# A change to a kernel

A Trainium2 kernel in Tile. Each change is traced through the code before it is run; then its result is given, and at the end why.

## The inputs

From the reference program:

~~~python
D_MODEL = 2048
BATCH = 1
SEQ = 512
DEPTH = 1
CHUNK = 64
GDN_HEAD_DIM = 128
GDN_WIDTH = D_MODEL // 2
GDN_HEADS = GDN_WIDTH // GDN_HEAD_DIM
SC_WIDTH = D_MODEL - GDN_WIDTH
GDN_CONV = 4
SC_CONV = 3
FFN_CONV = 3
N_MEM = 256
XATTN_HEADS = 4
XATTN_HEAD_DIM = D_MODEL // XATTN_HEADS
D_FF = ((8 * D_MODEL // 3 + 255) // 256) * 256
N_MIX_IN = 4 * GDN_WIDTH + 2 * GDN_HEADS + 3 * SC_WIDTH
EPS = 1e-6
kernel_name = 'hybrid_gdn_shortconv_memxattn_convffn'
_drawn_inputs = setup_inputs
def setup_inputs(seed: int = 0) -> dict:
    key = jax.random.key(seed)
    ks = jax.random.split(key, 24)
    L, D = DEPTH, D_MODEL
    out_scale = (3 * DEPTH) ** -0.5
    def normal(k, shape, std):
        return jax.random.normal(k, shape, jnp.float32) * std
    def gain(k, shape):
        return 1.0 + normal(k, shape, 0.02)
    dt = jnp.exp(jax.random.uniform(ks[6], (L, GDN_HEADS), jnp.float32,
                                    math.log(1e-3), math.log(1e-1)))
    return {
        'x': normal(ks[0], (BATCH, SEQ, D), 1.0),
        'mem': normal(ks[1], (BATCH, N_MEM, D), 1.0),
        'mix_norm': gain(ks[2], (L, D)),
        'w_mix_in': normal(ks[3], (L, D, N_MIX_IN), D ** -0.5),
        'gdn_conv': normal(ks[4], (L, GDN_CONV, 3 * GDN_WIDTH), GDN_CONV ** -0.5),
        'gdn_a_log': jnp.log(jax.random.uniform(ks[5], (L, GDN_HEADS), jnp.float32, 1.0, 16.0)),
        'gdn_dt_bias': dt + jnp.log(-jnp.expm1(-dt)),
        'gdn_out_norm': gain(ks[7], (L, GDN_HEAD_DIM)),
        'sc_conv': normal(ks[8], (L, SC_CONV, SC_WIDTH), SC_CONV ** -0.5),
        'w_mix_out': normal(ks[9], (L, D, D), D ** -0.5 * out_scale),
        'xattn_norm': gain(ks[10], (L, D)),
        'mem_norm': gain(ks[11], (L, D)),
        'w_xq': normal(ks[12], (L, D, D), D ** -0.5),
        'w_xk': normal(ks[13], (L, D, D), D ** -0.5),
        'w_xv': normal(ks[14], (L, D, D), D ** -0.5),
        'w_xo': normal(ks[15], (L, D, D), D ** -0.5 * out_scale),
        'ffn_norm': gain(ks[16], (L, D)),
        'w_ffn_up': normal(ks[17], (L, D, 2 * D_FF), D ** -0.5),
        'ffn_conv': normal(ks[18], (L, FFN_CONV, 2 * D_FF), FFN_CONV ** -0.5),
        'w_ffn_down': normal(ks[19], (L, D_FF, D), D_FF ** -0.5 * out_scale),
        'final_norm': gain(ks[20], (D,)),
    }
def setup_inputs(seed=0):
    import zlib
    import numpy as np
    out = dict(_drawn_inputs(seed))
    spreads = {}
    factors = {'mix_norm': 3.627,
     'gdn_out_norm': 24.706,
     'xattn_norm': 8.0,
     'mem_norm': 8.0,
     'ffn_norm': 21.286,
     'final_norm': 8.252}
    for name, (base, spread) in spreads.items():
        noise = np.random.default_rng([zlib.crc32(name.encode()), seed]).standard_normal(out[name].shape)
        drawn = base * np.exp(spread * noise) if base else spread * noise
        out[name] = __import__('jax').numpy.asarray(drawn.astype(out[name].dtype))
    for name, factor in factors.items():
        out[name] = (out[name] * factor).astype(out[name].dtype)
    return out
~~~

## The kernel

This version passes the check below.

~~~python
from contextlib import ExitStack
import numpy as np
import concourse.bass as bass
import concourse.tile as tile
from concourse import mybir
from concourse._compat import with_exitstack
F32 = mybir.dt.float32
F32R = mybir.dt.float32r
AF = mybir.ActivationFunctionType
ALU = mybir.AluOpType
AX = mybir.AxisListType
P = 128
S = 512
D = 2048
KT = D // P
H = 8
NMEM = 256
XH = 4
XD = D // XH
DFF = 5632
NF = DFF // P
FC = 4
EPS = 1e-6
NEG = -1.0e30
B = 32
NB = P // B
G = 8
CB = B // G
C_MIXN, C_XN, C_MEMN, C_FFNN, C_FINN = 0, 16, 32, 48, 64
C_GCONV = 80
C_SCONV = C_GCONV + 24 * 4
C_FCONV = C_SCONV + 8 * 3
C_GAIN = C_FCONV + 88 * 3
C_ALOG = C_GAIN + 1
C_DTB = C_ALOG + 8
NCOL = C_DTB + 8
M_ID, M_U, M_ADDU, M_STRU, M_BLK = range(5)
NMASK = 5
def masks():
    r = np.arange(P)
    row, col = r[:, None], r[None, :]
    out = np.zeros((P, NMASK, P), np.float32)
    out[:, M_ID] = row == col
    out[:, M_U] = row <= col
    out[:, M_ADDU] = np.where(row <= col, 0.0, NEG)
    out[:, M_STRU] = row < col
    out[:, M_BLK] = row // B == col // B
    return out
def identities():
    out = np.zeros((4 * NB, G, CB, B), np.float32)
    for c in range(B):
        out[:, c // CB, c % CB, c] = 1.0
    return out.reshape(P, CB, B)
@with_exitstack
def trunk(ctx: ExitStack, tc: tile.TileContext, g):
    nc = tc.nc
    cpool = ctx.enter_context(tc.tile_pool(name="cpool", bufs=1))
    tp = ctx.enter_context(tc.tile_pool(name="tp", bufs=66))
    wp = ctx.enter_context(tc.tile_pool(name="wp", bufs=4))
    sp = ctx.enter_context(tc.tile_pool(name="sp", bufs=2))
    psm = ctx.enter_context(tc.tile_pool(name="psm", bufs=3, space=bass.MemoryType.PSUM))
    psg = ctx.enter_context(tc.tile_pool(name="psg", bufs=5, space=bass.MemoryType.PSUM))
    dpool = ctx.enter_context(tc.tile_pool(name="dpool", bufs=1, space=bass.MemoryType.DRAM))
    wk_d = dpool.tile([KT, P, XH * NMEM], F32, tag="wk_d", name="wk_d")
    mo_d = dpool.tile([2 * XH, P, D], F32, tag="mo_d", name="mo_d")
    x1_d = dpool.tile([KT, P, S], F32, tag="x1_d", name="x1_d")
    nd_d = [dpool.tile([4, NB, B, B], F32, tag=f"nd_d{i}", name=f"nd_d{i}") for i in range(2)]
    xd_d = [dpool.tile([4, NB, B, B], F32, tag=f"xd_d{i}", name=f"xd_d{i}") for i in range(2)]
    y_d = dpool.tile([H, P, S], F32, tag="y_d", name="y_d")
    gc_d = dpool.tile([4, H, P], F32, tag="gc_d", name="gc_d")
    uid = [0]
    def nm(s):
        uid[0] += 1
        return f"{s}_{uid[0]}"
    def T(s, dt=F32):
        return tp.tile([P, S], dt, tag="t", name=nm(s))
    def PM(s="pm"):
        return psm.tile([P, S], F32, tag="pm", name=nm(s))
    def PG(s="pg"):
        return psg.tile([P, S], F32, tag="pg", name=nm(s))
    def v4(ap):
        return ap.rearrange("p (j c) -> p j c", j=4)
    def f(ap):
        return ap.bitcast(F32)
    def bc(ap, n):
        return ap.unsqueeze(2).broadcast_to([P, ap.shape[1], n])
    cols = cpool.tile([P, NCOL], F32, tag="cols", name="cols")
    nc.sync.dma_start(cols, g["cols"])
    mk = cpool.tile([P, NMASK, P], F32, tag="mk", name="mk")
    ones = cpool.tile([P, P], F32, tag="ones", name="ones")
    nc.vector.memset(ones, 1.0)
    def col(c, n=1):
        return cols[:, c : c + n]
    def mrep(i):
        return mk[:, i : i + 1, :].broadcast_to([P, 4, P])
    cst = cpool.tile([P, 4], F32, tag="cst", name="cst")
    nc.vector.memset(cst[:, 0:1], EPS)
    nc.scalar.copy(cst[:, 2:3], cst[:, 0:1])
    nc.vector.memset(cst[:, 1:2], 128.0 * EPS * 4.0 * EPS)
    hgain = cpool.tile([P, 1], F32, tag="hgain", name="hgain")
    nc.vector.tensor_scalar(hgain, col(C_GAIN), 0.5, None, op0=ALU.mult)
    def wpiece(src):
        st = wp.tile([P, 1024], F32, tag="wst", name=nm("wst"), bufs=3)
        shape = list(src.shape)
        stv = st
        if len(shape) == 3:
            stv = st.rearrange("p (a b) -> p a b", a=shape[1])
        nc.sync.dma_start(stv, src)
        hi = wp.tile([P, 1024], F32R, tag="whi", name=nm("whi"))
        lo = wp.tile([P, 1024], F32R, tag="wlo", name=nm("wlo"))
        nc.scalar.copy(hi, st)
        nc.vector.tensor_tensor(lo, st, f(hi), op=ALU.subtract)
        return hi, lo
    def split(t, s):
        th, tl = T(s + "h", F32R), T(s + "l", F32R)
        nc.scalar.copy(th, t)
        nc.vector.tensor_tensor(tl, t, f(th), op=ALU.subtract)
        return th, tl
    def mm3(ps, wh, wl, xh, xl, first, last):
        nc.tensor.matmul(ps, wh, xh, start=first, stop=False)
        nc.tensor.matmul(ps, wh, xl, start=False, stop=False)
        nc.tensor.matmul(ps, wl, xh, start=False, stop=last)
    def proj(src, xs, ps, kt=KT, per=8, ready=None):
        for i in range(kt // per):
            hi, lo = ready[i] if ready else wpiece(src(i))
            for k in range(per):
                kk = i * per + k
                xh, xl = xs[kk]
                mm3(ps, hi[:, k * P : (k + 1) * P], lo[:, k * P : (k + 1) * P], xh, xl, kk == 0, kk == kt - 1)
    clock = [0.0]
    chains = []
    def weave(chain, wait):
        chains.append([chain, clock[0] + wait])
    def tick(cost):
        clock[0] += cost
        for c in list(chains):
            if c[1] <= clock[0]:
                held = next(c[0], None)
                if held is None:
                    chains.remove(c)
                else:
                    clock[0] += held[0]
                    c[1] = clock[0] + held[1]
    tiles = []
    for h in range(H):
        tiles += [4 * h + t for t in range(4)]
    for i in range(8):
        tiles += [32 + t * 8 + i for t in (1, 2, 0)]
    order = [(t, i) for t in tiles for i in range(2)]
    ahead = []
    def wproj(ps, xs):
        for i in range(2):
            while order and len(ahead) < 2:
                ahead.append(wpiece(g["w_mix"][order.pop(0)]))
            hi, lo = ahead.pop(0)
            for k in range(8):
                kk = i * 8 + k
                mm3(ps, hi[:, k * P : (k + 1) * P], lo[:, k * P : (k + 1) * P], *xs[kk], kk == 0, kk == KT - 1)
                tick(0.65)
    def rsqrt(ms, ps, scale, bias):
        n = ms.shape[1]
        def tmp(s2):
            if n >= 256:
                return T(s2)[:, :n]
            return sp.tile([P, n], F32, tag=f"rs{n}{s2}", name=nm(s2))
        y = tmp("rsy")
        nc.scalar.activation(y, ps, AF.Ln, scale=scale, bias=bias)
        nc.scalar.activation(y, y, AF.Exp, scale=-0.5)
        t = tmp("rst")
        nc.vector.tensor_tensor(t, y, y, op=ALU.mult)
        nc.vector.scalar_tensor_tensor(t, t, -0.5, ms, op0=ALU.mult, op1=ALU.mult)
        nc.vector.scalar_tensor_tensor(y, t, 1.5, y, op0=ALU.add, op1=ALU.mult)
        return y
    def rstd(ps, ms):
        nc.vector.tensor_scalar(ms, ps, 1.0 / D, EPS, op0=ALU.mult, op1=ALU.add)
        return rsqrt(ms, ps, 1.0 / D, cst[:, 0:1])
    def rstd_rows(accs):
        n = accs[0].shape[1]
        ps = PM("psn")[:, :n]
        for i, acc in enumerate(accs):
            nc.tensor.matmul(ps, ones, acc, start=i == 0, stop=i == len(accs) - 1)
        return rstd(ps, T("ms")[:, :n])
    def add_squares(acc, x, first):
        if first:
            nc.scalar.activation(acc, x, AF.Square)
        else:
            sq = T("sq")[:, : x.shape[1]]
            nc.scalar.activation(sq, x, AF.Square)
            nc.gpsimd.tensor_tensor(acc, acc, sq, op=ALU.add)
    macc = cpool.tile([P, S], F32, tag="macc", name="macc")
    mws, m2s = [], []
    early = {}
    for i in range(KT // 2):
        m2 = T("mem")
        nc.scalar.dma_start(m2.rearrange("p (k m) -> p k m", k=2), g["mem"][2 * i : 2 * i + 2].rearrange("k p m -> p k m"))
        m2s.append(m2)
    with tc.manual_schedule(engines={mybir.EngineType.Activation, mybir.EngineType.DVE, mybir.EngineType.SP}):
        for i in range(KT // 2):
            if i in (0, 2):
                early[0, i // 2] = wpiece(g["w_xk"][0, i // 2])
            mh, ml = T("mwh", F32R), T("mwl", F32R)
            for k in range(2):
                sl = slice(k * NMEM, (k + 1) * NMEM)
                c = col(C_MEMN + 2 * i + k)
                nc.scalar.activation(mh[:, sl], m2s[i][:, sl], AF.Identity, scale=c)
                nc.vector.scalar_tensor_tensor(ml[:, sl], m2s[i][:, sl], c, f(mh)[:, sl], op0=ALU.mult, op1=ALU.subtract)
                mws.append((mh[:, sl], ml[:, sl]))
    rmem = cpool.tile([P, 2, NMEM], F32, tag="rmem", name="rmem")
    def mem_norm():
        for i in range(KT // 2):
            add_squares(macc, m2s[i], i == 0)
        rmem_t = rstd_rows([macc[:, :NMEM], macc[:, NMEM:]])
        for k in range(2):
            nc.vector.tensor_copy(rmem[:, k, :], rmem_t)
    def mem_proj(w, then=None):
        out = []
        for n2 in range(KT // 2):
            ps = PM("psk")
            for q in range(2):
                first = [early[0, i] for i in range(2)] if then and n2 == 0 and q == 0 else None
                proj(lambda i: w[2 * n2 + q, i], mws, ps[:, q * NMEM : (q + 1) * NMEM], ready=first)
            if then and n2 == 0:
                then()
            t = T("kt")
            nc.vector.tensor_tensor(t.rearrange("p (q m) -> p q m", q=2), ps.rearrange("p (q m) -> p q m", q=2), rmem, op=ALU.mult)
            th, tl = T("kth", F32R), T("ktl", F32R)
            nc.scalar.copy(th, t)
            nc.vector.tensor_tensor(tl, t, f(th), op=ALU.subtract)
            for q in range(2):
                out.append((th[:, q * NMEM : (q + 1) * NMEM], tl[:, q * NMEM : (q + 1) * NMEM]))
        return out
    kts = mem_proj(g["w_xk"], mem_norm)
    nc.sync.dma_start(mk, g["masks"])
    ident = mk[:, M_ID, :]
    idb = cpool.tile([P, CB, B], F32, tag="idb", name="idb")
    nc.sync.dma_start(idb, g["idb"])
    xacc = cpool.tile([P, S], F32, tag="xacc", name="xacc")
    xts = []
    for i in range(KT):
        xt = T("x0")
        nc.gpsimd.dma_start(xt, g["x"][i])
        add_squares(xacc, xt, i == 0)
        xts.append(xt)
        wkt = [T("wka"), T("wkb")]
        for q in range(2):
            hi, lo = wpiece(g["w_xq"][i, q])
            ps = PG("pswk")
            for hh in range(2):
                for k in range(4):
                    kk = (2 * q + hh) * 4 + k
                    kl = hh * 4 + k
                    mm3(ps[:, hh * NMEM : (hh + 1) * NMEM], hi[:, kl * P : (kl + 1) * P], lo[:, kl * P : (kl + 1) * P], kts[kk][0], kts[kk][1], k == 0, k == 3)
            nc.scalar.activation(wkt[q], ps, AF.Identity, scale=col(C_XN + i))
            nc.scalar.dma_start(wk_d[i][:, q * S : (q + 1) * S], wkt[q])
    vts = mem_proj(g["w_xv"])
    NG = 2 * H
    wba = T("wba")[:, : KT * NG].rearrange("p (k n) -> p k n", k=KT)
    nc.sync.dma_start(wba, g["w_ba"])
    wb = T("wbs", F32R).rearrange("p (k n) -> p k n", k=KT)
    nc.scalar.copy(wb[:, :, 0:NG], wba)
    nc.vector.tensor_tensor(wb[:, :, NG:], wba, f(wb[:, :, 0:NG]), op=ALU.subtract)
    r0 = rstd_rows([xacc])
    hs = []
    for hd in range(XH):
        for ng in range(4):
            while len(hs) < min(KT, (hd * 4 + ng + 1) * KT // 13 + 1):
                i = len(hs)
                nc.vector.scalar_tensor_tensor(xts[i], xts[i], col(C_MIXN + i), r0, op0=ALU.mult, op1=ALU.mult)
                hs.append(split(xts[i], "h"))
            pss = [PG("psmo") for _ in range(2)]
            for q in range(2):
                hi, lo = wpiece(g["w_xo"][hd, ng, q])
                for mt in range(2):
                    for k in range(2):
                        kk = q * 2 + k
                        vh, vl = vts[hd * 4 + kk]
                        msl = slice(mt * P, (mt + 1) * P)
                        wsl = slice(k * S, (k + 1) * S)
                        nc.tensor.matmul(pss[mt], vh[:, msl], hi[:, wsl], start=kk == 0, stop=False)
                        nc.tensor.matmul(pss[mt], vh[:, msl], lo[:, wsl], start=False, stop=False)
                        nc.tensor.matmul(pss[mt], vl[:, msl], hi[:, wsl], start=False, stop=kk == 3)
            for mt in range(2):
                mt_t = T("mo")
                nc.scalar.copy(mt_t, pss[mt])
                nc.scalar.dma_start(mo_d[2 * hd + mt][:, ng * S : (ng + 1) * S], mt_t)
    def C32(s):
        return cpool.tile([P, 4, H], F32, tag=s, name=s)
    def rep4(ap):
        return ap.unsqueeze(1).broadcast_to([P, 4, H])
    beta, gr, tmp1 = C32("beta"), C32("gr"), C32("tmp1")
    gc, gl, kd, egl = C32("gc"), C32("gl"), C32("kd"), C32("egl")
    def gates(ps):
        rows = T("rows")[: 4 * H]
        nc.scalar.copy(rows, ps[: 4 * H])
        yield 0, 1.5
        pst = PG("psbt")
        for j in range(4):
            nc.tensor.transpose(pst[:, j * 4 * H : (j + 1) * 4 * H], rows[:, j * P : (j + 1) * P], ident[: 4 * H, : 4 * H])
        bat2 = cpool.tile([P, 4, 4 * H], F32, tag="bat2", name="bat2")
        nc.vector.tensor_copy(bat2, pst[:, : 16 * H].rearrange("p (j n) -> p j n", j=4))
        bat = cpool.tile([P, 4, 2 * H], F32, tag="bat", name="bat")
        nc.vector.tensor_tensor(bat, bat2[:, :, : 2 * H], bat2[:, :, 2 * H :], op=ALU.add)
        nc.scalar.activation(beta, bat[:, :, 0:8], AF.Exp, scale=-1.0)
        nc.vector.tensor_scalar(beta, beta, 1.0, None, op0=ALU.add)
        nc.vector.reciprocal(beta, beta)
        nc.vector.tensor_tensor(gr, bat[:, :, 8:16], rep4(col(C_DTB, 8)), op=ALU.add)
        nc.vector.scalar_tensor_tensor(tmp1, gr, -1.0, gr, op0=ALU.mult, op1=ALU.max)
        nc.scalar.activation(tmp1, tmp1, AF.Exp, scale=-1.0)
        nc.scalar.activation(tmp1, tmp1, AF.Ln, bias=1.0)
        nc.vector.scalar_tensor_tensor(gr, gr, 0.0, tmp1, op0=ALU.max, op1=ALU.add)
        na = cpool.tile([P, H], F32, tag="na", name="na")
        nc.scalar.activation(na, col(C_ALOG, 8), AF.Exp)
        nc.vector.scalar_tensor_tensor(gr, gr, -1.0, rep4(na), op0=ALU.mult, op1=ALU.mult)
        yield 0.9, 8.0
        psc = PG("psgc")
        gr2 = gr.rearrange("p j h -> p (j h)")
        nc.tensor.matmul(psc[:, 0:32], mk[:, M_U, :], gr2, start=True, stop=True)
        nc.tensor.matmul(psc[:, 32:64], ones, gr2, start=True, stop=True)
        nc.vector.tensor_copy(gc.rearrange("p j h -> p (j h)"), psc[:, 0:32])
        nc.vector.tensor_copy(gl.rearrange("p j h -> p (j h)"), psc[:, 32:64])
        nc.vector.tensor_tensor(kd, gl, gc, op=ALU.subtract)
        nc.scalar.activation(kd, kd, AF.Exp)
        nc.scalar.activation(egl, gl, AF.Exp)
        yield 0.9, 1.5
        psg_t = PG("psgt")
        nc.tensor.transpose(psg_t[0:32, 0:P], gc.rearrange("p j h -> p (j h)"), ident)
        gct = cpool.tile([32, P], F32, tag="gct", name="gct")
        nc.scalar.copy(gct, psg_t[0:32, 0:P])
        nc.gpsimd.dma_start(gc_d.rearrange("j h c -> (j h) c"), gct)
        yield 0.2, 0
    psba = PM("psba")
    for k in range(KT):
        nc.tensor.matmul(psba[: 2 * NG], wb[:, k], hs[k][0], start=k == 0, stop=False)
        nc.tensor.matmul(psba[:NG], wb[:, k, 0:NG], hs[k][1], start=False, stop=k == KT - 1)
    weave(gates(psba), 0)
    def conv(ps, acc, c, taps):
        nc.scalar.activation(acc, ps, AF.Identity, scale=col(c + taps - 1))
        for i in range(1, taps):
            nc.vector.scalar_tensor_tensor(acc[:, i:], ps[:, : S - i], col(c + taps - 1 - i), acc[:, i:], op0=ALU.mult, op1=ALU.add)
    ys = [None] * KT
    def qkvz(h):
        out = []
        for t in range(3):
            ps = PM("psq")
            wproj(ps, hs)
            acc = T("cv")
            conv(ps, acc, C_GCONV + (t * 8 + h) * 4, 4)
            th = T("th")
            nc.scalar.activation(th, acc, AF.Tanh, scale=0.5)
            nc.vector.scalar_tensor_tensor(acc, th, 1.0, acc, op0=ALU.add, op1=ALU.mult)
            out.append(acc)
        z = T("z")
        weave(delta(h, *out, z), 6.0)
        ps = PM("psz")
        wproj(ps, hs)
        nc.scalar.activation(z, ps, AF.Tanh, scale=0.5)
        nc.vector.scalar_tensor_tensor(z, z, 1.0, ps, op0=ALU.add, op1=ALU.mult)
    def four(ps, lhs, rhs):
        for j in range(4):
            nc.tensor.matmul(v4(ps)[:, j], lhs(j), rhs(j), start=True, stop=True)
    def delta(h, q, k, v, z):
        q4, k4, v4_ = v4(q), v4(k), v4(v)
        gb = T("gb")
        nc.gpsimd.dma_start(v4(gb), gc_d[:, h, :].unsqueeze(0).broadcast_to([P, 4, P]))
        dt = T("dt")
        for j in range(4):
            nc.vector.scalar_tensor_tensor(v4(dt)[:, j], v4(gb)[:, j], gc[:, j, h : h + 1], mk[:, M_ADDU, :], op0=ALU.subtract, op1=ALU.add)
        nc.scalar.activation(dt, dt, AF.Exp)
        qd, ke = T("qd"), gb
        nc.scalar.activation(ke, gb, AF.Exp)
        nc.gpsimd.tensor_tensor(qd, ke, q, op=ALU.mult)
        nc.gpsimd.tensor_tensor(ke, ke, k, op=ALU.mult)
        dts = T("dts")
        nc.gpsimd.tensor_tensor(v4(dts), v4(dt), mrep(M_STRU), op=ALU.mult)
        pst = PG("pskt")
        for j in range(4):
            nc.tensor.transpose(v4(pst)[:, j], k4[:, j], ident)
        yield 0.5, 0
        ss = sp.tile([P, 4], F32, tag="ss", name=nm("ss"))
        junk = T("junk")
        for j in range(4):
            nc.scalar.activation(v4(junk)[:, j], v4(pst)[:, j], AF.Square, accum_out=ss[:, j : j + 1])
        nc.vector.tensor_scalar(ss, ss, 4.0 * EPS, None, op0=ALU.add)
        bk = sp.tile([P, 4], F32, tag="bk", name=nm("bk"))
        nc.vector.reciprocal(bk, ss)
        nc.vector.tensor_tensor(bk, bk, beta[:, :, h], op=ALU.mult)
        nk = sp.tile([P, 4], F32, tag="nk", name=nm("nk"))
        nc.scalar.activation(nk, ss, AF.Ln, scale=0.25)
        nc.scalar.activation(nk, nk, AF.Exp, scale=0.5)
        kx = T("kx")
        nc.vector.tensor_tensor(v4(kx), v4(pst), bc(kd[:, :, h], P), op=ALU.mult)
        psk = PG("pskk")
        four(psk, lambda j: k4[:, j], lambda j: k4[:, j])
        yield 0.9, 0
        nt = T("nt")
        for j in range(4):
            nc.vector.scalar_tensor_tensor(v4(nt)[:, j], v4(psk)[:, j], bk[:, j : j + 1], v4(dts)[:, j], op0=ALU.mult, op1=ALU.mult)
        psq = PG("pskq")
        four(psq, lambda j: k4[:, j], lambda j: q4[:, j])
        nc.vector.tensor_tensor(dt, psq, dt, op=ALU.mult)
        at = dt
        yield 0.9, 0
        psv = PG("psvt")
        for j in range(4):
            nc.tensor.transpose(v4(psv)[:, j], v4_[:, j], ident)
        nc.vector.tensor_tensor(v4(v), v4(psv), bc(nk, P), op=ALU.mult)
        yield 0.5, 2.5
        nd = T("nd")
        nc.vector.tensor_tensor(v4(nd), v4(nt), mrep(M_BLK), op=ALU.mult)
        ndc = T("ndc")[:, : 4 * B].rearrange("p (j c) -> p j c", j=4)
        nc.vector.tensor_reduce(ndc, v4(nd).rearrange("p j (b c) -> p j c b", c=B), axis=AX.X, op=ALU.add)
        nc.sync.dma_start(nd_d[h % 2].rearrange("j b r c -> (b r) j c"), ndc)
        ab = []
        for i in range(2):
            t = T("ab")
            src = nd_d[h % 2][:, :, i * B // 2 : (i + 1) * B // 2, :].rearrange("j b r c -> (j b) (r c)")
            nc.sync.dma_start(t, src.unsqueeze(1).broadcast_to([4 * NB, G, B * B // 2]))
            ab.append(t.rearrange("p (r c) -> p r c", c=B))
        x = T("xb")[:, : CB * B].rearrange("p (c r) -> p c r", c=CB)
        nc.gpsimd.tensor_copy(x, idb)
        tm = T("tm")
        yield 0, 12.0
        for m in range(B - 1):
            r = B - 1 - m
            t = tm[:, : r * CB].rearrange("p (c i) -> p c i", c=CB)
            am = ab[m // (B // 2)][:, m % (B // 2), m + 1 :].unsqueeze(1).broadcast_to([P, CB, r])
            nc.vector.tensor_tensor(t, am, x[:, :, m : m + 1].broadcast_to([P, CB, r]), op=ALU.mult)
            nc.vector.tensor_tensor(x[:, :, m + 1 :], x[:, :, m + 1 :], t, op=ALU.subtract)
            if m % 3 == 2:
                yield 0, 2.5
        nc.sync.dma_start(xd_d[h % 2].rearrange("j b (g c) r -> (j b g) c r", g=G), x)
        xd = T("xd")[:, : 4 * B].rearrange("p (j r) -> p j r", j=4)
        nc.sync.dma_start(xd, xd_d[h % 2].rearrange("j b c r -> (b c) j r"))
        pt = T("pt")
        blk = mk[:, M_BLK, :].rearrange("p (b c) -> p b c", c=B).unsqueeze(1).broadcast_to([P, 4, NB, B])
        nc.vector.tensor_tensor(v4(pt).rearrange("p j (b c) -> p j b c", c=B), xd.unsqueeze(2).broadcast_to([P, 4, NB, B]), blk, op=ALU.mult)
        yield 0, 9.0
        psa = PG("psa")
        for j in range(4):
            nc.tensor.transpose(v4(psa)[:, j], v4(pt)[:, j], ident)
        bt = T("bt")
        nc.scalar.copy(bt, psa)
        yield 0.5, 1.2
        for s in (32, 64):
            pairs = [(slice(2 * i * s, (2 * i + 1) * s), slice((2 * i + 1) * s, (2 * i + 2) * s)) for i in range(P // (2 * s))]
            ps1 = PG("ps1")
            ww = T("ww")
            for ev, od in pairs:
                for j in range(4):
                    nc.tensor.matmul(v4(ps1)[od, j, ev], v4(nt)[ev, j, od], v4(bt)[ev, j, ev], start=True, stop=True)
                nc.scalar.copy(v4(ww)[od, :, ev], v4(ps1)[od, :, ev])
            yield 0.5, 1.2
            ps2 = PG("ps2")
            for ev, od in pairs:
                for j in range(4):
                    nc.tensor.matmul(v4(ps2)[ev, j, od], v4(ww)[od, j, ev], v4(pt)[od, j, od], start=True, stop=True)
            if s == 32:
                ev, od = pairs[0]
                for j in range(4):
                    nc.tensor.matmul(v4(ps2)[od, j, ev], v4(pt)[od, j, od], v4(ww)[od, j, ev], start=True, stop=True)
                nc.vector.tensor_tensor(v4(bt)[od, :, ev], v4(bt)[od, :, ev], v4(ps2)[od, :, ev], op=ALU.subtract)
            for ev, od in pairs:
                nc.vector.tensor_tensor(v4(pt)[ev, :, od], v4(pt)[ev, :, od], v4(ps2)[ev, :, od], op=ALU.subtract)
            yield 0.7, 1.5
        pso = PG("pso")
        st = None
        for j in range(4):
            r = v4(v)[:, j]
            if j:
                pr = PG("pr")
                nc.tensor.matmul(pr[:, :P], v4(ke)[:, j], st, start=True, stop=True)
                nc.vector.tensor_tensor(r, r, pr[:, :P], op=ALU.subtract)
                yield 0.3, 1.0
            pv = PG("pv")
            nc.tensor.matmul(pv[:, :P], v4(pt)[:, j], r, start=True, stop=True)
            vn = sp.tile([P, P], F32, tag="vn", name=nm("vn"))
            nc.scalar.activation(vn, pv[:, :P], AF.Identity, scale=bk[:, j : j + 1])
            yield 0.3, 1.2
            if j:
                nc.tensor.matmul(v4(pso)[:, j], st, v4(qd)[:, j], start=True, stop=False)
            nc.tensor.matmul(v4(pso)[:, j], vn, v4(at)[:, j], start=j == 0, stop=True)
            if j < 3:
                pss = PG("pss")
                nc.tensor.matmul(pss[:, :P], v4(kx)[:, j], vn, start=True, stop=True)
                sn = sp.tile([P, P], F32, tag="st", name=nm("st"))
                if j:
                    nc.vector.scalar_tensor_tensor(sn, st, egl[:, j, h : h + 1], pss[:, :P], op0=ALU.mult, op1=ALU.add)
                else:
                    nc.vector.tensor_copy(sn, pss[:, :P])
                st = sn
            yield 0.6, 1.2
        s1 = T("s1")
        nc.scalar.activation(q, q, AF.Square, scale=0.128)
        nc.scalar.activation(s1, pso, AF.Square)
        nc.gpsimd.tensor_tensor(s1, s1, q, op=ALU.add)
        yield 0, 3.0
        psn = PG("psn")
        nc.tensor.matmul(psn, ones, s1, start=True, stop=True)
        nc.scalar.activation(s1, psn, AF.Ln, bias=cst[:, 1:2], scale=1.0 / P)
        nc.scalar.activation(s1, s1, AF.Exp, scale=-0.5)
        y = T("y")
        nc.vector.scalar_tensor_tensor(y, pso, hgain, s1, op0=ALU.mult, op1=ALU.mult)
        nc.gpsimd.tensor_tensor(y, y, z, op=ALU.mult)
        nc.sync.dma_start(y_d[h], y)
        yield 0.9, 0
    for h in range(H):
        qkvz(h)
    for i in range(8):
        for t in (1, 2, 0):
            ps = PM("pssc")
            wproj(ps, hs)
            if t == 1:
                cg = T("cg")
                nc.scalar.copy(cg, ps)
            elif t == 2:
                nc.vector.tensor_tensor(cg, ps, cg, op=ALU.mult)
                y = T("ysc")
                c = C_SCONV + 3 * i
                nc.scalar.activation(y, cg, AF.Identity, scale=col(c + 2))
                for a in (1, 2):
                    nc.vector.scalar_tensor_tensor(y[:, a:], cg[:, : S - a], col(c + 2 - a), y[:, a:], op0=ALU.mult, op1=ALU.add)
            else:
                nc.vector.tensor_tensor(y, ps, y, op=ALU.mult)
        ys[8 + i] = y
    while chains:
        tick(1.0)
    for h in range(H):
        ys[h] = T("yg")
        nc.sync.dma_start(ys[h], y_d[h])
    yp = [split(y, "yp") for y in ys]
    acc1 = cpool.tile([P, S], F32, tag="macc", name="acc1")
    x1p = []
    for n in range(KT):
        ps = PM("psx1")
        proj(lambda i: g["w_mo"][n, i], yp, ps)
        x0 = T("x0r")
        nc.sync.dma_start(x0, g["x"][n])
        nc.vector.tensor_tensor(x0, ps, x0, op=ALU.add)
        nc.sync.dma_start(x1_d[n], x0)
        add_squares(acc1, x0, n == 0)
        x1p.append(split(x0, "x1"))
    rs1 = cpool.tile([P, 4], F32, tag="rs1", name="rs1")
    nrs = cpool.tile([P, 4], F32, tag="nrs", name="nrs")
    def att_norm():
        psr = PG("psr")
        for j in range(4):
            nc.tensor.matmul(psr[:, j : j + 1], acc1[:, j * P : (j + 1) * P], ones[:, 0:1], start=True, stop=True)
        ms4 = cpool.tile([P, 4], F32, tag="ms4", name="ms4")
        nc.vector.tensor_scalar(rs1, rstd(psr[:, 0:4], ms4), XD**-0.5, None, op0=ALU.mult)
        nc.vector.tensor_scalar(nrs, rs1, -1.0, None, op0=ALU.mult)
    pth = [T("pth", F32R) for _ in range(8)]
    ptl = [T("ptl", F32R) for _ in range(8)]
    probs = []
    def turn():
        while probs:
            j, gq, pr = probs.pop(0)
            pt4 = PG("ppt")
            for a in range(4):
                nc.tensor.transpose(v4(pt4)[:, a], v4(pr)[:, a], ident)
            for a in range(4):
                dst = slice(j * P, (j + 1) * P)
                nc.scalar.copy(pth[4 * gq + a][:, dst], v4(pt4)[:, a])
                nc.vector.tensor_tensor(ptl[4 * gq + a][:, dst], v4(pt4)[:, a], f(pth[4 * gq + a])[:, dst], op=ALU.subtract)
    for half in range(2):
        for gq in range(2):
            pss = [(PG if gq else PM)("pss") for _ in range(2)]
            for kp in range(KT // 2):
                hi, lo = wpiece(wk_d[2 * kp : 2 * kp + 2, :, gq * S : (gq + 1) * S].rearrange("k p m -> p k m"))
                for tq in range(2):
                    tsl = slice((2 * half + tq) * P, (2 * half + tq + 1) * P)
                    for k in range(2):
                        kk = 2 * kp + k
                        xh, xl = x1p[kk]
                        wsl = slice(k * S, (k + 1) * S)
                        nc.tensor.matmul(pss[tq], xh[:, tsl], hi[:, wsl], start=kk == 0, stop=False)
                        nc.tensor.matmul(pss[tq], xh[:, tsl], lo[:, wsl], start=False, stop=False)
                        nc.tensor.matmul(pss[tq], xl[:, tsl], hi[:, wsl], start=False, stop=kk == KT - 1)
            turn()
            if half == 0 and gq == 0:
                att_norm()
            for tq in range(2):
                j = 2 * half + tq
                s3 = pss[tq].rearrange("p (h m) -> p h m", h=2)
                mx = sp.tile([P, 2], F32, tag="mx", name=nm("mx"))
                nc.vector.tensor_reduce(mx, s3, axis=AX.X, op=ALU.max)
                nc.vector.tensor_scalar(mx, mx, nrs[:, j : j + 1], None, op0=ALU.mult)
                pr = T("pr")
                p3 = pr.rearrange("p (h m) -> p h m", h=2)
                sm = sp.tile([P, 2], F32, tag="sm", name=nm("sm"))
                for hh in range(2):
                    nc.scalar.activation(p3[:, hh], s3[:, hh], AF.Exp, bias=mx[:, hh : hh + 1], scale=rs1[:, j : j + 1], accum_out=sm[:, hh : hh + 1])
                nc.vector.reciprocal(sm, sm)
                nc.vector.tensor_tensor(p3, p3, bc(sm, NMEM), op=ALU.mult)
                probs.append((j, gq, pr))
    pp = list(zip(pth, ptl))
    acc2 = cpool.tile([P, S], F32, tag="xacc", name="acc2")
    x2, x2p = [], []
    x2s = []
    def out_proj(n, part):
        if part == 0:
            x2s.append((PM("psx2"), *wpiece(mo_d[:, :, n * P : (n + 1) * P].rearrange("k p n -> p k n"))))
        ps, hi, lo = x2s[n]
        for k in range(4 * part, 4 * part + 4):
            mm3(ps, hi[:, k * P : (k + 1) * P], lo[:, k * P : (k + 1) * P], *pp[k], k == 0, k == 7)
    for n in range(2):
        out_proj(n, 0)
    turn()
    for n in range(KT):
        if n >= 2:
            out_proj(n, 0)
        out_proj(n, 1)
        ps = x2s[n][0]
        x1 = T("x2")
        nc.sync.dma_start(x1, x1_d[n])
        nc.vector.tensor_tensor(x1, ps, x1, op=ALU.add)
        add_squares(acc2, x1, n == 0)
        th, tl = T("x2h", F32R), T("x2l", F32R)
        c = col(C_FFNN + n)
        nc.scalar.activation(th, x1, AF.Identity, scale=c)
        nc.vector.scalar_tensor_tensor(tl, x1, c, f(th), op0=ALU.mult, op1=ALU.subtract)
        x2.append(x1)
        x2p.append((th, tl))
    r2 = []
    acc3 = cpool.tile([P, S], F32, tag="macc", name="acc3")
    def ffn_up(c):
        out = []
        for i in range(FC * c, FC * c + FC):
            us = []
            for t in (i, NF + i):
                ps = PM("psu")
                proj(lambda i2: g["w_up"][t, i2], x2p, ps)
                if not r2:
                    r2.append(rstd_rows([acc2]))
                u = T("u")
                nc.vector.tensor_tensor(u, ps, r2[0], op=ALU.mult)
                cv = T("ucv")
                cc = C_FCONV + 3 * t
                nc.scalar.activation(cv, u, AF.Identity, scale=col(cc + 2))
                for a in (1, 2):
                    nc.vector.scalar_tensor_tensor(cv[:, a:], u[:, : S - a], col(cc + 2 - a), cv[:, a:], op0=ALU.mult, op1=ALU.add)
                us.append(cv)
            nc.scalar.activation(us[0], us[0], AF.Silu)
            nc.vector.tensor_tensor(us[0], us[0], us[1], op=ALU.mult)
            out.append(split(us[0], "hd"))
        return out
    def ffn_down(c, hid):
        for n2 in range(KT // 2):
            hi, lo = wpiece(g["w_dn"][c, n2])
            for q in range(2):
                n = 2 * n2 + q
                ps = PG("psd")
                for k in range(FC):
                    o = k * 2 * P + q * P
                    mm3(ps, hi[:, o : o + P], lo[:, o : o + P], hid[k][0], hid[k][1], k == 0, k == FC - 1)
                nc.vector.tensor_tensor(x2[n], ps, x2[n], op=ALU.add)
    def ffn_down_last(c, hid):
        S2 = S // 2
        for half in range(2):
            ts = slice(half * S2, (half + 1) * S2)
            for n2 in range(KT // 2):
                hi, lo = wpiece(g["w_dn"][c, n2])
                for q in range(2):
                    n = 2 * n2 + q
                    ps = PG("psd")[:, :S2]
                    for k in range(FC):
                        o = k * 2 * P + q * P
                        mm3(ps, hi[:, o : o + P], lo[:, o : o + P], hid[k][0][:, ts], hid[k][1][:, ts], k == 0, k == FC - 1)
                    xn = x2[n][:, ts]
                    nc.vector.tensor_tensor(xn, ps, xn, op=ALU.add)
                    if n == KT - 1:
                        last = T("sq")[:, :S2]
                        nc.scalar.activation(last, xn, AF.Square)
                    else:
                        add_squares(acc3[:, ts], xn, n == 0)
            r3 = rstd_rows([acc3[:, ts], last])
            if half == 0:
                nc.scalar.activation(cst[:, 3:4], r3[:, 0:1], AF.Ln)
            for n in range(KT):
                if n % 2 == 0:
                    o2 = T("o")
                o = o2[:, (n % 2) * S2 : (n % 2 + 1) * S2]
                xn = x2[n][:, ts]
                c2 = col(C_FINN + n)
                if n in (1, 4, 7, 9, 12, 14):
                    nc.scalar.activation(xn, xn, AF.Identity, scale=c2)
                    nc.gpsimd.tensor_tensor(o, xn, r3, op=ALU.mult)
                else:
                    nc.vector.scalar_tensor_tensor(o, xn, c2, r3, op0=ALU.mult, op1=ALU.mult)
                if n % 2:
                    nc.sync.dma_start(g["out"][n - 1 : n + 1, :, ts].rearrange("k p s -> p k s"), o2.rearrange("p (k s) -> p k s", k=2))
    prev = None
    for c in range(NF // FC):
        hid = ffn_up(c)
        if prev is not None:
            ffn_down(c - 1, prev)
        prev = hid
    ffn_down_last(NF // FC - 1, prev)
def kernel(**inputs):
    import concourse.bacc as bacc
    from concourse.bass_utils import run_bass_kernel_spmd
    a = {k: np.asarray(v) for k, v in inputs.items()}
    W = 1024
    def tiles(w):
        n = w.shape[1] // P
        return np.ascontiguousarray(w.reshape(2, 8, P, n, P).transpose(3, 0, 2, 1, 4)).reshape(n, 2, P, 1024)
    wm = a["w_mix_in"][0]
    order = []
    for h in range(H):
        for t in range(4):
            order.append(wm[:, t * W + h * P : t * W + (h + 1) * P])
    order.append(wm[:, 4 * W + 2 * H :])
    w_mix = tiles(np.concatenate(order, axis=1))
    def vec(v):
        return v.reshape(-1, P).T
    def taps(w):
        return w.reshape(w.shape[0], -1, P).transpose(2, 1, 0).reshape(P, -1)
    cols = np.concatenate(
        [vec(a["mix_norm"][0]), vec(a["xattn_norm"][0]), vec(a["mem_norm"][0]), vec(a["ffn_norm"][0]), vec(a["final_norm"]),
         taps(a["gdn_conv"][0]), taps(a["sc_conv"][0]), taps(a["ffn_conv"][0]), vec(a["gdn_out_norm"][0]),
         np.broadcast_to(a["gdn_a_log"][0], (P, H)), np.broadcast_to(a["gdn_dt_bias"][0], (P, H))], axis=1)
    arrays = {
        "x": np.ascontiguousarray(a["x"][0].T).reshape(KT, P, S),
        "mem": np.ascontiguousarray(a["mem"][0].T).reshape(KT, P, NMEM),
        "cols": np.ascontiguousarray(cols),
        "masks": masks(),
        "idb": identities(),
        "w_mix": w_mix,
        "w_ba": np.ascontiguousarray(wm[:, 4 * W : 4 * W + 2 * H].reshape(KT, P, 2 * H).transpose(1, 0, 2)),
        "w_mo": tiles(a["w_mix_out"][0]),
        "w_xk": tiles(a["w_xk"][0]),
        "w_xv": tiles(a["w_xv"][0]),
        "w_xq": np.ascontiguousarray(a["w_xq"][0].reshape(KT, P, 2, 8, P).transpose(0, 2, 4, 3, 1)).reshape(KT, 2, P, 1024),
        "w_xo": np.ascontiguousarray(a["w_xo"][0].reshape(XH, 2, 2, P, 4, S).transpose(0, 4, 1, 3, 2, 5)).reshape(XH, 4, 2, P, 1024),
        "w_up": tiles(a["w_ffn_up"][0]),
        "w_dn": np.ascontiguousarray(a["w_ffn_down"][0].reshape(NF // FC, FC, P, KT // 2, 2 * P).transpose(0, 3, 2, 1, 4)).reshape(NF // FC, KT // 2, P, 1024),
    }
    nc = bacc.Bacc("TRN2", target_bir_lowering=False, num_devices=1)
    g = {n: nc.dram_tensor(f"in_{n}", v.shape, F32, kind="ExternalInput").ap() for n, v in arrays.items()}
    g["out"] = nc.dram_tensor("out_x", (KT, P, S), F32, kind="ExternalOutput").ap()
    with tile.TileContext(nc) as tc:
        trunk(tc, g)
    r = run_bass_kernel_spmd(nc, [{f"in_{n}": v for n, v in arrays.items()}], core_ids=[0])
    out = r.results[0]["out_x"]
    return np.ascontiguousarray(out.reshape(D, S).T).reshape(1, S, D)
~~~

## The check

Each version is built for the chip and then run in the instruction-level simulator with its race detector on. The run must end, and the outputs must be finite and agree with the reference within bounds. A version can fail by a data race, a semaphore race, a deadlock, NaN or inf, wrong values, a read of memory that it has not written, or a refusal by the build. The simulator fills memory that was never written with NaN and refuses most reads of bytes that still belong to an earlier tile. Tile gives a tile its slot at its first write; tiles of one tag take their slots in the order in which the code first writes them, while other ready work may be reordered; a deadlock over slots is found when the kernel is built. The race detector takes semaphore waits and drains, with what follows from them, as order. Queue order serves between TensorE's matmuls and transposes, except in the row-tile case below; on another engine it does not order a compute instruction's write after an earlier compute instruction's read, whatever the distance. It also counts as data races, when nothing orders them, two engines on one PSUM bank and 32-partition quadrant, reads included; two matmuls from different row tiles of one tiling mode into one bank and quadrant; and two Pool instructions in which different Q7 cores both read or both write the same 16 partitions, the cores being counted from each operand's start partition. A wait on an engine's compute instruction covers its earlier compute instructions. Most reads of SBUF or PSUM bytes last written under another tensor's name are refused, padding included.

## Change 1, to the kernel above

~~~diff
--- before.py
+++ after.py
@@ -22,6 +22,7 @@
 FC = 4
 EPS = 1e-6
 NEG = -1.0e30
+WST = 3
 B = 32
 NB = P // B
 G = 8
@@ -85,7 +86,7 @@
     def bc(ap, n):
         return ap.unsqueeze(2).broadcast_to([P, ap.shape[1], n])
     cols = cpool.tile([P, NCOL], F32, tag="cols", name="cols")
-    nc.sync.dma_start(cols, g["cols"])
+    nc.sync.dma_start(cols[:, :C_FFNN], g["cols"][:, :C_FFNN])
     mk = cpool.tile([P, NMASK, P], F32, tag="mk", name="mk")
     ones = cpool.tile([P, P], F32, tag="ones", name="ones")
     nc.vector.memset(ones, 1.0)
@@ -100,7 +101,7 @@
     hgain = cpool.tile([P, 1], F32, tag="hgain", name="hgain")
     nc.vector.tensor_scalar(hgain, col(C_GAIN), 0.5, None, op0=ALU.mult)
     def wpiece(src):
-        st = wp.tile([P, 1024], F32, tag="wst", name=nm("wst"), bufs=3)
+        st = wp.tile([P, 1024], F32, tag="wst", name=nm("wst"), bufs=WST)
         shape = list(src.shape)
         stv = st
         if len(shape) == 3:
@@ -188,51 +189,94 @@
             nc.scalar.activation(sq, x, AF.Square)
             nc.gpsimd.tensor_tensor(acc, acc, sq, op=ALU.add)
     macc = cpool.tile([P, S], F32, tag="macc", name="macc")
-    mws, m2s = [], []
+    mws = []
+    m2s = [T("mem") for _ in range(KT // 2)]
+    def load_mem(i):
+        nc.sync.dma_start(m2s[i].rearrange("p (k m) -> p k m", k=2), g["mem"][2 * i : 2 * i + 2].rearrange("k p m -> p k m"))
+    def raw_piece(src):
+        t = wp.tile([P, 1024], F32, tag="wst", name=nm("wst"), bufs=WST)
+        nc.sync.dma_start(t, src)
+        return t
+    def parts(t):
+        hi = wp.tile([P, 1024], F32R, tag="whi", name=nm("whi"))
+        lo = wp.tile([P, 1024], F32R, tag="wlo", name=nm("wlo"))
+        nc.scalar.copy(hi, t)
+        nc.vector.tensor_tensor(lo, t, f(hi), op=ALU.subtract)
+        return hi, lo
+    def mem_parts(i):
+        mh, ml = T("mwh", F32R), T("mwl", F32R)
+        for k in range(2):
+            sl = slice(k * NMEM, (k + 1) * NMEM)
+            c = col(C_MEMN + 2 * i + k)
+            nc.scalar.activation(mh[:, sl], m2s[i][:, sl], AF.Identity, scale=c)
+            nc.vector.scalar_tensor_tensor(ml[:, sl], m2s[i][:, sl], c, f(mh)[:, sl], op0=ALU.mult, op1=ALU.subtract)
+            mws.append((mh[:, sl], ml[:, sl]))
     early = {}
-    for i in range(KT // 2):
-        m2 = T("mem")
-        nc.scalar.dma_start(m2.rearrange("p (k m) -> p k m", k=2), g["mem"][2 * i : 2 * i + 2].rearrange("k p m -> p k m"))
-        m2s.append(m2)
     with tc.manual_schedule(engines={mybir.EngineType.Activation, mybir.EngineType.DVE, mybir.EngineType.SP}):
-        for i in range(KT // 2):
-            if i in (0, 2):
-                early[0, i // 2] = wpiece(g["w_xk"][0, i // 2])
-            mh, ml = T("mwh", F32R), T("mwl", F32R)
-            for k in range(2):
-                sl = slice(k * NMEM, (k + 1) * NMEM)
-                c = col(C_MEMN + 2 * i + k)
-                nc.scalar.activation(mh[:, sl], m2s[i][:, sl], AF.Identity, scale=c)
-                nc.vector.scalar_tensor_tensor(ml[:, sl], m2s[i][:, sl], c, f(mh)[:, sl], op0=ALU.mult, op1=ALU.subtract)
-                mws.append((mh[:, sl], ml[:, sl]))
+        load_mem(0)
+        e0 = raw_piece(g["w_xk"][0, 0])
+        e1 = raw_piece(g["w_xk"][1, 0])
+        for i in (1, 2, 3):
+            load_mem(i)
+        e2 = raw_piece(g["w_xk"][0, 1])
+        e3 = raw_piece(g["w_xk"][1, 1])
+        for i in (4, 5, 6, 7):
+            load_mem(i)
+        nc.sync.dma_start(cols[:, C_FFNN:], g["cols"][:, C_FFNN:])
+        early[0, 0] = parts(e0)
+        mem_parts(0)
+        early[1, 0] = parts(e1)
+        for i in (1, 2, 3):
+            mem_parts(i)
+        early[0, 1] = parts(e2)
+        mem_parts(4)
+        early[1, 1] = parts(e3)
+        for i in (5, 6, 7):
+            mem_parts(i)
     rmem = cpool.tile([P, 2, NMEM], F32, tag="rmem", name="rmem")
     def mem_norm():
-        for i in range(KT // 2):
-            add_squares(macc, m2s[i], i == 0)
         rmem_t = rstd_rows([macc[:, :NMEM], macc[:, NMEM:]])
         for k in range(2):
             nc.vector.tensor_copy(rmem[:, k, :], rmem_t)
-    def mem_proj(w, then=None):
-        out = []
+    def mem_proj(w, begin=False):
+        out, held = [], []
         for n2 in range(KT // 2):
-            ps = PM("psk")
-            for q in range(2):
-                first = [early[0, i] for i in range(2)] if then and n2 == 0 and q == 0 else None
-                proj(lambda i: w[2 * n2 + q, i], mws, ps[:, q * NMEM : (q + 1) * NMEM], ready=first)
-            if then and n2 == 0:
-                then()
-            t = T("kt")
-            nc.vector.tensor_tensor(t.rearrange("p (q m) -> p q m", q=2), ps.rearrange("p (q m) -> p q m", q=2), rmem, op=ALU.mult)
-            th, tl = T("kth", F32R), T("ktl", F32R)
-            nc.scalar.copy(th, t)
-            nc.vector.tensor_tensor(tl, t, f(th), op=ALU.subtract)
-            for q in range(2):
-                out.append((th[:, q * NMEM : (q + 1) * NMEM], tl[:, q * NMEM : (q + 1) * NMEM]))
+            if begin and n2 == 0:
+                ps = [PG("psk")[:, :NMEM] for _ in range(2)]
+                for i in range(2):
+                    for k in range(8):
+                        for q in range(2):
+                            hi, lo = early[q, i]
+                            mm3(ps[q], hi[:, k * P : (k + 1) * P], lo[:, k * P : (k + 1) * P], *mws[8 * i + k], i == 0 and k == 0, i == 1 and k == 7)
+                for i in range(KT // 2):
+                    add_squares(macc, m2s[i], i == 0)
+            else:
+                bank = (PG if begin else PM)("psk")
+                ps = [bank[:, q * NMEM : (q + 1) * NMEM] for q in range(2)]
+                for q in range(2):
+                    proj(lambda i: w[2 * n2 + q, i], mws, ps[q])
+            held.append(ps)
+            if begin and n2 < 2:
+                continue
+            if begin and n2 == 2:
+                mem_norm()
+            for ps in held:
+                t = T("kt")
+                for q in range(2):
+                    nc.vector.tensor_tensor(t[:, q * NMEM : (q + 1) * NMEM], ps[q], rmem[:, q], op=ALU.mult)
+                th, tl = T("kth", F32R), T("ktl", F32R)
+                nc.scalar.copy(th, t)
+                nc.vector.tensor_tensor(tl, t, f(th), op=ALU.subtract)
+                for q in range(2):
+                    out.append((th[:, q * NMEM : (q + 1) * NMEM], tl[:, q * NMEM : (q + 1) * NMEM]))
+            held = []
         return out
-    kts = mem_proj(g["w_xk"], mem_norm)
+    kts = mem_proj(g["w_xk"], True)
+    nc.vector.tensor_copy(mk[:, 0, 0:1], f(kts[0][0])[:, 0:1])
     nc.sync.dma_start(mk, g["masks"])
     ident = mk[:, M_ID, :]
     idb = cpool.tile([P, CB, B], F32, tag="idb", name="idb")
+    nc.vector.tensor_copy(idb[:, 0, 0:1], f(kts[0][0])[:, 0:1])
     nc.sync.dma_start(idb, g["idb"])
     xacc = cpool.tile([P, S], F32, tag="xacc", name="xacc")
     xts = []
~~~

### Trace

1. The diff, in order.
 - Constant `WST = 3` is added, used as `bufs` of tag `wst`.
 - The `cols` load now covers `[:, :C_FFNN]`, which is columns 0 to 47.
 - `wpiece` takes `bufs=WST`, the same 3 slots.
 - The start is rewritten: `m2s` holds eight `T("mem")` tiles filled by `nc.sync` DMAs. `raw_piece`, `parts` and `mem_parts` split loading from conversion. Four raw pieces of `w_xk` use tag `wst`, four pairs use `whi`/`wlo`, and a second load fills `cols[:, C_FFNN:]`.
 - `mem_norm` loses its `add_squares` loop.
 - `mem_proj(w, begin)` uses `pg` banks when `begin` is true, holds three results, and scales each half by `rmem[:, q]`.
 - One-column `tensor_copy` writes are added into `mk` and `idb` ahead of their DMAs.

2. `WST`: `raw_piece` and `wpiece` both allocate tag `wst` with shape `[P, 1024]` and 3 slots. No size or slot count differs from before. This closes at once.

3. The split of `cols`. The constants are C_FFNN = 48, C_FINN = 64, C_GCONV = 80, C_SCONV = 80 + 96 = 176, C_FCONV = 176 + 24 = 200, C_GAIN = 200 + 264 = 464, C_ALOG = 465, C_DTB = 473 and NCOL = 481. The first DMA writes columns 0 to 47 and the second writes 48 to 480, so together they cover the tile. The question is who reads a column of 48 or more before the second DMA in code order.

4. Readers in code order after the first load:
 - `nc.vector.memset(ones, 1.0)` and the `cst` writes do not touch `cols`.
 - Next comes the unchanged context line `nc.vector.tensor_scalar(hgain, col(C_GAIN), 0.5, None, op0=ALU.mult)`. `col(464)` is `cols[:, 464:465]`, and the line stands above `def wpiece`.
 - The only write of column 464 is now `nc.sync.dma_start(cols[:, C_FFNN:], g["cols"][:, C_FFNN:])`, inside the manual block much further down.

 Could the later DMA still serve this read? Dependencies are tracked from the order in which the code issues accesses. A read followed by a write makes the write wait for the read, not the reverse. The DMA therefore has to come after the `hgain` read. Even with the freedom to reorder ready work, that overlap is an ordering edge. Column 464 has no writer before its read on any schedule.

5. Could an earlier write have put something in those bytes? `cols` is the first tile of `cpool`, with its own tag and one slot, and nothing else writes it before. The bytes of column 464 are never written at the moment of the read, so they hold the simulator's fill of NaN. `hgain` is written once and never recomputed. Its later reader is `nc.vector.scalar_tensor_tensor(y, pso, hgain, s1, ...)` in `delta`, so NaN would spread into every head's `y`, then `y_d`, and the output. The read itself comes first.

6. The other columns: `mem_parts` uses `C_MEMN + 2*i + k`, from 32 to 47, inside the first load. `C_XN + i` is 16 to 31 and `C_MIXN + i` is 0 to 15, also inside. Convolution taps, `C_ALOG`, `C_DTB`, `C_FFNN` and `C_FINN` are read only after the manual block, hence after the second DMA in code. The `hgain` read is the single early one.

7. Slots of `wst` in the manual block. `e0`, `e1`, `e2` take the three slots, and `e3` is the fourth and needs `e0`'s slot. `e0` is released by the copy and the subtract of `parts(e0)`, which come later in the code but on ACT and DVE. Those need only `e0`'s load and `whi`/`wlo` slots 0. Behind `e3` on SP stand `load_mem(4)` to `load_mem(7)` and the second `cols` load. ACT's run up to that point is `parts(e0)`, which needs none of them. Does this form a cycle? The chain is SP `e3` → ACT/DVE `parts(e0)` → SP `e0`, already issued. It ends, provided the manual order is kept per engine, as the `engines=` argument suggests. How that builder option treats a slot wait is not in the printed lines.

8. `whi`/`wlo` have 4 slots and the block fills exactly four of each: `early[0,0]`, `[1,0]`, `[0,1]`, `[1,1]`. The first further `wpiece`, in n2 = 1, waits for the n2 = 0 matmuls on `early[q, 0]`. These depend on `mws[0..7]`, from `mem_parts(0..3)`, all issued earlier. No cycle follows.

9. Values of the first projection. `e1` loads `w_xk[1, 0]`, matching `early[1, 0]` read as `early[q, i]` with q = 1. `mem_parts` runs 0, 1, 2, 3, 4, 5, 6, 7, so `mws[8*i + k]` runs 0 to 15 in order. `start` is true at i = 0, k = 0 and `stop` at i = 1, k = 7. The two groups interleave in two separate `pg` tiles, hence separate banks. The Trainium skill's PSUM page says a `first_mm` clears bits of its own bank only, so neither group disturbs the other.

10. For n2 = 1 and 2 one bank holds both q halves, one group after the other: q = 0 is complete before q = 1 starts, so clearing its bits loses no partial sum. Live `pg` tiles are 2 + 1 + 1 = 4 of 5 when `mem_norm` runs on a `pm` bank. At n2 = 3 the fifth is free, and the held ones drain once `rmem` is written. `held` is emptied at the end of each pass, so `out` gets n2 = 0, 1, 2 in order and then 3 to 7. That gives 16 entries.

11. `macc` is summed in the n2 = 0 pass, with i == 0 writing first, before `mem_norm` at n2 = 2. `rmem[:, q]` is `[P, 256]`, and each half of `t` is multiplied by it with one PSUM input. That is legal for VectorE, which the Trainium skill limits to one PSUM tensor input.

12. The copies into `mk[:, 0, 0:1]` and `idb[:, 0, 0:1]` read `f(kts[0][0])`, written by the scalar copy. The later DMAs overwrite the whole of both tiles, and that same-byte overlap is a tracked write after write. Both inputs are written, so nothing is lost.

13. Weighing: the slot wait in step 7 closes on the per-engine order, and the bank use and indices close. What remains is step 4: `hgain` reads `cols[:, 464:465]` before any write of it, certain on every schedule and among the first Vector instructions. The forecast is a failure by a read of memory that was never written, with NaN showing on the way as the nearest alternative label.

Verdict before the run: it reads memory that it has not written, or goes out of bounds (chance of passing: 3 in 100).

### Result

The version read memory that it had not written, or went out of bounds.

~~~text
RuntimeError: Attempt to read data for sbuf tensor cols_84 (id: 6) accessed memory that's uninitialized
~~~

## Why change 1 failed

Another version passed the same check. Against the failing version:

~~~diff
--- before.py
+++ after.py
@@ -98,8 +98,6 @@
     nc.vector.memset(cst[:, 0:1], EPS)
     nc.scalar.copy(cst[:, 2:3], cst[:, 0:1])
     nc.vector.memset(cst[:, 1:2], 128.0 * EPS * 4.0 * EPS)
-    hgain = cpool.tile([P, 1], F32, tag="hgain", name="hgain")
-    nc.vector.tensor_scalar(hgain, col(C_GAIN), 0.5, None, op0=ALU.mult)
     def wpiece(src):
         st = wp.tile([P, 1024], F32, tag="wst", name=nm("wst"), bufs=WST)
         shape = list(src.shape)
@@ -233,6 +231,9 @@
         early[1, 1] = parts(e3)
         for i in (5, 6, 7):
             mem_parts(i)
+        add_squares(macc, m2s[0], True)
+    hgain = cpool.tile([P, 1], F32, tag="hgain", name="hgain")
+    nc.vector.tensor_scalar(hgain, col(C_GAIN), 0.5, None, op0=ALU.mult)
     rmem = cpool.tile([P, 2, NMEM], F32, tag="rmem", name="rmem")
     def mem_norm():
         rmem_t = rstd_rows([macc[:, :NMEM], macc[:, NMEM:]])
@@ -248,8 +249,8 @@
                         for q in range(2):
                             hi, lo = early[q, i]
                             mm3(ps[q], hi[:, k * P : (k + 1) * P], lo[:, k * P : (k + 1) * P], *mws[8 * i + k], i == 0 and k == 0, i == 1 and k == 7)
-                for i in range(KT // 2):
-                    add_squares(macc, m2s[i], i == 0)
+                for i in range(1, KT // 2):
+                    add_squares(macc, m2s[i], False)
             else:
                 bank = (PG if begin else PM)("psk")
                 ps = [bank[:, q * NMEM : (q + 1) * NMEM] for q in range(2)]
~~~

Change 1 splits the `cols` load. The first DMA, `nc.sync.dma_start(cols[:, :C_FFNN], ...)`, now writes only columns 0 to 47; columns 48 to 480 arrive with `nc.sync.dma_start(cols[:, C_FFNN:], ...)` inside the manual block. Between them, in code order, stands the unchanged line `nc.vector.tensor_scalar(hgain, col(C_GAIN), 0.5, None, op0=ALU.mult)`, which reads column 464. Tile tracks dependencies by access history, so the later DMA becomes a write after that read and cannot feed it. The read meets bytes never written, and the simulator refuses it. The message names `cols`; the reader must be the `hgain` line, as it is the only read of a column from 48 up before the second load.

In the earlier passing kernel the same line was protected by `nc.sync.dma_start(cols, g["cols"])`, which filled all 481 columns.

The repair deletes the two `hgain` lines there and places them after the manual block, behind the second load. That cures the fault: the read now depends on the DMA that writes its bytes. The moved `add_squares` is not needed for it.

The deciding rule comes from the code's order and the message. A chip would be harmed: by the code, `hgain` would be computed from leftover SBUF bytes and would scale every `y` in `delta` (not run).

The trace in hindsight. The forecast was right, and step 4 decided it: column 464 is read before its only writer in code order; step 5 adds that nothing else had written those bytes. The recounted constants (C_GAIN = 464, NCOL = 481) hold.

Two steps are false in a detail. Step 8 says of the n2 = 0 matmuls on `early[q, 0]` that they depend on `mws[0..7]`, "from `mem_parts(0..3)`, all issued earlier", which holds, but "The first further `wpiece`, in n2 = 1, waits for the n2 = 0 matmuls" is true only of its `whi`/`wlo` writes; its `wst` load waits for the conversion of `e1`. Step 10 says that `held` is emptied at the end of each pass; at n2 = 0 and 1 the `continue` skips `held = []`, which is why three results are held at n2 = 2. The order and the count of 16 that it draws still hold.

Step 7 rests on an unprinted builder option. The passing version keeps that load order, so the result there settles that the block builds without a deadlock.

To carry over. When one load of a constant tile is split and part of it is moved later, list every reader of the moved columns, including unchanged lines between the two loads, and check that each follows the new load in code order.
